# A change to a kernel

A Trainium2 kernel in raw Bass. Each change is traced through the code before it is run; then its result is given, and at the end why.

## The inputs

From the reference program:

~~~python
D_MODEL = 1024
BATCH = 1
SEQ = 256
DEPTH = 1
HEAD_DIM = 64
N_NSA_HEADS = 8
N_NSA_KV = 2
NSA_REP = N_NSA_HEADS // N_NSA_KV
N_FOX_HEADS = 4
N_SB_HEADS = 4
D_NSA = N_NSA_HEADS * HEAD_DIM
D_FOX = N_FOX_HEADS * HEAD_DIM
D_SB = N_SB_HEADS * HEAD_DIM
D_MIX = D_NSA + D_FOX + D_SB
N_NSA_BRANCH = 3
CMP_LEN = 32
CMP_STRIDE = 16
CMP_HIDDEN = 128
SEL_LEN = 64
SEL_TOPK = 16
WINDOW = 512
Q_BLOCK = 128
N_EXPERTS = 32
TOP_K = 4
D_EXPERT = D_MODEL
SWIGLU_LIMIT = 7.0
SWIGLU_ALPHA = 1.702
MOE_BLOCK = 256
DEEPNORM_ALPHA = (2 * DEPTH) ** 0.25
DEEPNORM_BETA = (8 * DEPTH) ** -0.25
LN_EPS = 1e-5
RMS_EPS = 1e-6
NEG_INF = -1e30
FORGET_BIAS_INIT = 3.0
COL_NSA_Q = D_NSA
COL_NSA_KV = N_NSA_BRANCH * 2 * N_NSA_KV * HEAD_DIM
COL_NSA_GATE = N_NSA_BRANCH * N_NSA_HEADS
COL_FOX_QKV = 3 * D_FOX
COL_FOX_F = N_FOX_HEADS
COL_SB_QKV = 3 * D_SB
OFF_NSA_KV = COL_NSA_Q
OFF_NSA_GATE = OFF_NSA_KV + COL_NSA_KV
OFF_FOX_QKV = OFF_NSA_GATE + COL_NSA_GATE
F32 = jnp.float32
~~~

The reference program's inputs, by name, type and shape:

~~~text
x: float32 [1, 256, 1024]
w_in: float32 [1, 1024, 2844]
b_in: float32 [1, 2844]
cmp_pos_k: float32 [1, 32, 64]
cmp_pos_v: float32 [1, 32, 64]
cmp_w1_k: float32 [1, 2048, 128]
cmp_w2_k: float32 [1, 128, 64]
cmp_w1_v: float32 [1, 2048, 128]
cmp_w2_v: float32 [1, 128, 64]
g_out: float32 [1, 1024]
w_out: float32 [1, 1024, 1024]
ln1_g: float32 [1, 1024]
ln1_b: float32 [1, 1024]
router_w: float32 [1, 1024, 32]
router_b: float32 [1, 32]
w_gate_up: float32 [1, 32, 1024, 2048]
b_gate_up: float32 [1, 32, 2048]
w_down: float32 [1, 32, 1024, 1024]
b_down: float32 [1, 32, 1024]
ln2_g: float32 [1, 1024]
ln2_b: float32 [1, 1024]
~~~

## The kernel

This version passes the check below. Parts that the changes do not touch are left out, as marked.

~~~python
from contextlib import ExitStack
import concourse.bass as bass
from concourse import mybir
ALU = mybir.AluOpType
ACT = mybir.ActivationFunctionType
AX = mybir.AxisListType
F32 = mybir.dt.float32
BF16 = mybir.dt.bfloat16
U32 = mybir.dt.uint32
I32 = mybir.dt.int32
P = 128
TOKENS = 256
TB = TOKENS // P
D = 1024
KT = D // P
DH = 64
CMP_LEN, CMP_STRIDE, CMP_BLOCKS = 32, 16, 16
N_EXPERTS = 32
TOP_K = 4
PAIRS = N_EXPERTS // 2
SLOTS = 64
XSLOTS = 32
MAX_EXTRA = (TOKENS - SLOTS) // XSLOTS
EXPERTS_PADDED = N_EXPERTS + 2
GU_CHUNKS = 4
DN_CHUNKS = 4
ALPHA = 2.0 ** 0.25
SCALE = DH ** -0.5
LN_EPS, RMS_EPS = 1e-5, 1e-6
# ... lines 30 to 40 left out
def hybrid_layer(nc, x, w_in, b_in, pos_k, pos_v, w1_k, w2_k, w1_v, w2_v, g_out, w_out, ln1_g, ln1_b,
                 router_w, router_b, w_gu, b_gu, w_dn, b_dn, ln2_g, ln2_b, out):
    with ExitStack() as ctx:
# ... lines 44 to 47 left out
        GU = KT * 2 * D
        WB = sb("WB", 2 * GU + KT * D)
        reg_b, reg_a, reg_dn = WB[:, 0:GU], WB[:, GU:2 * GU], WB[:, 2 * GU:2 * GU + KT * D]
        gu_slot = [reg_a.rearrange("p (k n) -> p k n", k=KT), reg_b.rearrange("p (k n) -> p k n", k=KT)]
        dn_slot = reg_dn.rearrange("p (k n) -> p k n", k=KT)
# ... lines 53 to 65 left out
        def carver(region):
            at = [0]
            def take(cols, **shape):
                a = region[:, at[0]:at[0] + cols]
                at[0] += cols
                if shape:
                    names = " ".join(shape)
                    a = a.rearrange(f"p ({names}) -> p {names}", **shape)
                return a
            return take
        X = sb("X", TB * D)
        x_sb = X[:, :].rearrange("p (b d) -> p b d", b=TB)
# ... lines 78 to 81 left out
        take = carver(S2[:, :])
# ... lines 83 to 88 left out
        take = carver(S2[:, KT * TOKENS:])
# ... lines 90 to 92 left out
        take = carver(S2[:, :])
        xg = take(KT * 2 * SLOTS, k=KT, s=2 * SLOTS)
# ... lines 95 to 97 left out
        actT = take(512, c=4, s=P)
        ysb = take(1024, n=2, d=512)
        actTx = take(256, c=4, s=2 * XSLOTS)
        act_x = yx = take(512)
        xgx = yx[:, 0:KT * XSLOTS].rearrange("p (k s) -> p k s", k=KT)
        CTx = take(TB * P, b=TB, t=P)
        ohwx = take(TB * P, b=TB, s=P)
        ohx = take(TB * XSLOTS, b=TB, s=XSLOTS)
        ohw = take(TB * P, b=TB, s=P)
        CT = take(TB * P, b=TB, t=P)
# ... lines 108 to 114 stand in the diff
        iota_s = take(SLOTS)
        pidx = take(SLOTS)
        posm = take(EXPERTS_PADDED * TB, e=EXPERTS_PADDED, b=TB)
        wts = take(EXPERTS_PADDED * TB, e=EXPERTS_PADDED, b=TB)
        lg = take(TB * N_EXPERTS, b=TB, e=N_EXPERTS)
# ... lines 120 to 122 left out
        st = take(TB * 12 + 4 * TB)
# ... lines 124 to 132 left out
        before = take(2 * P)
# ... lines 134 to 137 left out
        take = carver(reg_b)
# ... lines 139 to 145 left out
        take = carver(reg_b[:, QUARTER:])
# ... lines 147 to 156 left out
        take = carver(reg_b[:, QUARTER:QUARTER + 4096])
# ... lines 158 to 160 left out
        take = carver(reg_b[:, QUARTER + 4096:QUARTER + 4096 + 4 * 288])
# ... lines 162 to 164 left out
        take = carver(reg_b[:, kv2_at:QUARTER])
# ... lines 166 to 169 left out
        take = carver(S2[:, 5888:])
# ... lines 171 to 177 left out
        take = carver(reg_a[:, 0:GU // 2])
# ... lines 179 to 182 left out
        sp = [take(768) for _ in range(2)]
# ... lines 184 to 186 left out
        take = take_b
# ... lines 188 to 191 left out
        mx = [take(4) for _ in range(3)]
        nmx = [take(4) for _ in range(3)]
        sm = [take(4) for _ in range(3)]
        rr = [take(4) for _ in range(3)]
# ... lines 196 to 201 left out
        csm = take(16)
        ones1 = take(1)
        PB = [ctx.enter_context(nc.psum_tensor(f"PB{i}", [P, 512], F32)) for i in range(8)]
        names = """x_in smalls rows_ld rows_ps bv_ld w1ld wo_ld ln_ld ln2_ld bdn_ld bgu_ld cst zer xt_ps xt_sb proj
# ... lines 206 to 214 stand in the diff
        s_dnl = [[sem(f"s_dnl{e}{c}") for c in range(DN_CHUNKS)] for e in range(2)]
        block = ctx.enter_context(nc.Block())
        feat = [("kc", C_KC, 0), ("vc", C_VC, 0), ("ks", C_KS, 1), ("kw", C_KW, 1),
                ("q0", 0, 2), ("q1", 1, 2), ("q2", 2, 2), ("q3", 3, 2),
# ... lines 219 to 254 left out
            def link(ins):
                n[0] += 1
                ins.then_inc(s[name], 1)
                eng.wait_ge(s[name], n[0])
            return link
        @block.sync
        def _(sp_):
            sp = sp_
            sp.dma_start(x_sb, x[0].rearrange("(b p) d -> p b d", p=P)).then_inc(s["x_in"], 16)
# ... lines 264 to 284 left out
            dn_v = w_dn[0].rearrange("e (k p) n -> e p k n", p=P)
            def load_gu(i, par, c):
                kk = KT // GU_CHUNKS
                src = gu_v[2 * i + par] if isinstance(i, int) else gu_v[bass.ds(2 * i + par, 1)].rearrange("e p k n -> (e p) k n")
                sp.dma_start(gu_slot[par][:, kk * c:kk * c + kk, :], src[:, kk * c:kk * c + kk, :]).then_inc(s_gul[par][c], 16)
            def load_dn(i, par, c):
                kk = KT // DN_CHUNKS
                src = dn_v[2 * i + par] if isinstance(i, int) else dn_v[bass.ds(2 * i + par, 1)].rearrange("e p k n -> (e p) k n")
                sp.dma_start(dn_slot[:, kk * c:kk * c + kk, :], src[:, kk * c:kk * c + kk, :]).then_inc(s_dnl[par][c], 16)
# ... lines 294 to 296 left out
            def use_by_extra_blocks(c):
                return sp.snap(sp.snap(xcount, min_val=0, max_val=96) * 4 + (c + 1), min_val=1, max_val=4 * 97)
# ... lines 299 to 310 left out
            for t, src in ((lng, ln1_g), (lnb, ln1_b)):
                sp.dma_start(t, src[0:1, :].broadcast_to([P, D])).then_inc(s["ln_ld"], 16)
# ... lines 313 to 326 left out
            for c in range(DN_CHUNKS):
                load_dn(0, 0, c)
            sp.wait_ge(s["nx_ok"], 1)
            with sp.Fori(0, PAIRS - 1) as i:
                for par in range(2):
                    count_extra_blocks(2 * i + par)
                    for c in range(GU_CHUNKS):
                        xc = use_by_extra_blocks(c)
                        sp.wait_ge(s["guc"], i * (2 * GU_CHUNKS) + (par * GU_CHUNKS + c + 1))
                        sp.wait_ge(s["xguc"], xc)
                        load_gu(i + 1, par, c)
                    for c in range(DN_CHUNKS):
                        xc = use_by_extra_blocks(c)
                        sp.wait_ge(s["dn_used"], i * (2 * DN_CHUNKS) + (par * DN_CHUNKS + c + 1))
# ... lines 341 to 359 stand in the diff
            sel_op = pool.affine_select
            link(pool.memset(ident, 0.0))
            sel_op(out=ident, in_=ident, compare_op=ALU.not_equal, fill=1.0, base=0, pattern=[[-1, P]],
                   channel_multiplier=1).then_inc(s["cst"], 1)
# ... lines 364 to 383 left out
            pool.tensor_scalar(pidx[32:64, :], pidx[32:64, :], -32.0, None, ALU.add).then_inc(s["tables"], 1)
# ... lines 385 to 412 left out
            pool.tensor_scalar(y, x_sb, ALPHA, None, ALU.mult).then_inc(s["xa"], 1)
            for j in range(2):
# ... lines 415 to 417 left out
                pool.tensor_tensor(zm[j], zc[j], strict_add, ALU.add).then_inc(s["zmk"], 1)
# ... lines 419 to 422 left out
            def reciprocal_deviation(n):
                pool.wait_ge(s["lnstat"], n + 1)
                o = 24 + 4 * (n % 2)
# ... lines 426 to 433 stand in the diff
        def _(act):
            link = chain(act, "a_self")
            for dst, src in ((w2sb[:, 0:DH], w2_k[0]), (w2sb[:, DH:2 * DH], w2_v[0]),
                             (rb, router_b[0:1, :].broadcast_to([P, N_EXPERTS]))):
                act.dma_start(dst, src).then_inc(s["smalls"], 16)
            for b in (1, 3):
                act.wait_ge(s["xt_ps"], b + 1)
                act.activation(xT[:, 2 * b:2 * b + 2, :].rearrange("p k t -> p (k t)"), PB[b][:, :], ACT.Copy)\
# ... lines 442 to 479 left out
            def pta(u):
# ... lines 481 to 483 left out
                act.activation(PT[u % 2][:, 0:384], PB[4][:, 0:384], ACT.Copy).then_inc(s["pta"], 1)
            def squares(i):
# ... lines 486 to 494 left out
                act.activation(oT[:, i, :], ps, ACT.Copy, scale=cols[:, G_OUT_COL + i:G_OUT_COL + i + 1]).then_inc(s["oscaled"], 1)
            for t in range(NSA + 3):
                if t < NSA:
                    exps(t)
                if t == 1:
                    act.wait_ge(s["pct"], 1)
                    act.activation(PcT, PB[5][:, 0:256], ACT.Copy).then_inc(s["pct_sb"], 1)
# ... lines 502 to 532 left out
            act.dma_start(bgu[32:32 + N_EXPERTS, 0:D], b_gu[0][:, D:2 * D]).then_inc(s["bgu_ld"], 16)
            for b in range(TB):
                for h in range(2):
                    act.wait_ge(s["x1t"], 2 * b + h + 1)
                    act.activation(x1T[:, 4 * h:4 * h + 4, P * b:P * b + P],
                                   PB[x1t_bank(b, h)][:, :].rearrange("p (k t) -> p k t", k=4), ACT.Copy)\
# ... lines 539 to 546 stand in the diff
            def slots_to_sbuf(h, bank, n):
                act.wait_ge(s["ga"], n)
                act.activation(xg[:, 4 * h:4 * h + 4, :].rearrange("p k s -> p (k s)"), PB[bank][:, :], ACT.Copy)\
                   .then_inc(s["xg_ok"], 1)
# ... lines 551 to 554 left out
            def extra_slots():
                act.reg_add(xcount, xcount, 1)
                xc = act.snap(xcount, min_val=1, max_val=96)
                act.wait_ge(s["xga"], xc)
                act.activation(yx[:, 0:KT * XSLOTS], PB[4][:, 0:KT * XSLOTS], ACT.Copy).then_inc(s["xxg"], 1)
# ... lines 560 to 562 left out
            def extra_act_copy():
                xc = act.snap(xcount, min_val=1, max_val=96)
                act.wait_ge(s["xct"], xc)
                act.activation(CTx[:, :, :].rearrange("p b t -> p (b t)"), PB[7][:, 0:256], ACT.Copy)\
                   .then_inc(s["xctd"], 1)
                act.wait_ge(s["xat"], xc)
                act.activation(actTx[:, :, :].rearrange("p c s -> p (c s)"), PB[6][:, 0:256], ACT.Copy)\
                   .then_inc(s["xactT"], 1)
            def extra_outputs():
                act.wait_ge(s["xdnc"], act.snap(act.snap(xcount, min_val=0, max_val=96) * 4 + DN_CHUNKS, min_val=1, max_val=4 * 97))
                act.activation(yx, PB[6][:, :], ACT.Copy).then_inc(s["xyd"], 1)
            def sigmoid(n):
                act.wait_ge(s["g_ok"], n)
                act.activation(act_sb, gt, ACT.Sigmoid, scale=SWIGLU_ALPHA).then_inc(s["sig"], 1)
            def act_columns(bank, n):
                act.wait_ge(s["at"], n)
                act.activation(actT[:, :, :].rearrange("p c s -> p (c s)"), PB[bank][:, :], ACT.Copy)\
# ... lines 580 to 586 stand in the diff
                act.wait_ge(s["dn_used"], n * DN_CHUNKS)
                act.activation(ysb[64 * e:64 * e + 64, 1, :], PB[7][64:128, :], ACT.Copy).then_inc(s["ysb_ok"], 1)
            def extra_blocks(t):
                n = act.value_load(nx[0:1, t:t + 1] if isinstance(t, int) else nx[0:1, bass.ds(t, 1)], min_val=0,
                                   max_val=MAX_EXTRA)
                with act.If(n > 0):
                    with act.Fori(0, n):
                        extra_slots()
                        extra_sigmoid()
                        extra_act_copy()
# ... lines 597 to 606 stand in the diff
            extra_blocks(0)
            with act.Fori(0, PAIRS - 1) as i:
                sigmoid(2 * i + 2)
                slots_to_sbuf(0, 6, 2 * i + 3)
                slots_to_sbuf(1, 4, 2 * i + 4)
                expert_output(0, 2 * i + 1)
                act_columns(6, 2 * i + 2)
                extra_blocks(2 * i + 1)
                sigmoid(2 * i + 3)
                expert_output(1, 2 * i + 2)
# ... lines 617 to 627 stand in the diff
            def mm(o, l, r, start, stop):
                return mm_(o, l, r, start=start, stop=stop, skip_group_check=True)
            pe.wait_ge(s["x_in"], 16)
            pe.wait_ge(s["cst"], 1)
            for b4 in range(4):
                for k in (2 * b4, 2 * b4 + 1):
                    for b in range(TB):
                        ins = tr(PB[b4][:, (k % 2) * 256 + P * b:(k % 2) * 256 + P * b + P],
                                 x_sb[:, b, P * k:P * k + P], ident)
                ins.then_inc(s["xt_ps"], 1)
            pe.wait_ge(s["rows_ld"], 16 * 8)
            tr(PB[7][:, 0:N_ROWS], rows[0:N_ROWS, :], ident[0:N_ROWS, 0:N_ROWS]).then_inc(s["rows_ps"], 1)
            pe.wait_ge(s["xt_sb"], 4)
            def project(n):
# ... lines 642 to 650 left out
                for k in range(KT):
# ... lines 652 to 660 left out
                    else:
                        c, w_, _, _ = toks[base]
# ... lines 663 to 678 left out
            tr(PB[5][:, 0:64], hx[0:64, :], ident[0:64, 0:64]).then_inc(s["hidt"], 1)
# ... lines 680 to 704 left out
            def transposes(u):
                pe.wait_ge(s["scaled"], u + 1)
                l = L[u % 3]
                for h in range(2):
# ... lines 709 to 716 left out
                    tr(PB[4 + h][:, 256:384], l[:, 384 + 256 * h:512 + 256 * h], ident).then_inc(s["pts"], 1)
# ... lines 718 to 793 left out
            def out_project(n):
                g, b, h = op_order[n]
                bank = PB[op_bank[n]]
# ... lines 797 to 842 left out
            pe.wait_ge(s["foldok"], 1)
            for b in range(TB):
                for h in range(2):
                    pe.wait_ge(s["x1ok"], 2 * b + h + 1)
                    if b == 1 and h == 0:
                        pe.wait_ge(s["ymix"], 12)
                    for k in range(4):
                        ins = tr(PB[x1t_bank(b, h)][:, P * k:P * k + P],
# ... lines 851 to 856 stand in the diff
                for k in range(KT):
                    if k % 4 == 0:
                        pe.wait_ge(s["x1tsb"], 2 * b + k // 4 + 1)
                    q = 32 * (k % 4)
                    ins = mm(PB[b][q:q + 32, 0:P], rw[:, k, :], x1T[:, k, P * b:P * b + P], k < 4, k >= 4)
                ins.then_inc(s["lgp"], 1)
                pe.wait_ge(s["lgc"], b + 1)
                mm(PB[b][:, 256:256 + N_EXPERTS], lgT[:, b, :], fold, True, True).then_inc(s["lgt"], 1)
            pe.wait_ge(s["route"], 1)
# ... lines 866 to 868 left out
            pe.wait_ge(s["route"], 2)
            mm(PB[2][:, 32:64], before[:, 0:P], msk[:, 1, :], False, False)
            mm(PB[2][:, 64:96], before[:, P:256], msk[:, 1, :], False, True).then_inc(s["cntp"], 1)
            acc = lambda b, h: PB[2 * b + h]
            def gather(h, bank):
# ... lines 874 to 877 left out
                ins.then_inc(s["ga"], 1)
            def combine():
                for b in range(TB):
                    for h in range(2):
                        ins = mm(acc(b, h)[:, :], CT[:, b, :], ysb[:, h, :], False, False)
                ins.then_inc(s["comb"], 1)
            def gate_up_chunk(c, e):
                for k in range(2 * c, 2 * c + 2):
                    for n in range(4):
                        ins = mm(PB[4 + n // 2][64 * (n % 2):64 * (n % 2) + 64, :], xg[:, k, 64 * e:64 * e + 64],
                                 gu_slot[e][:, k, 512 * n:512 * n + 512], k == 0, False)
                return ins
# ... lines 890 to 895 left out
            def gate_up_bias(e):
                for n in range(4):
                    r = 32 * (n // 2)
                    ins = mm(PB[4 + n // 2][64 * (n % 2):64 * (n % 2) + 64, :], sel[r:r + 32, e, :],
                             bgu[r:r + 32, 512 * (n % 2):512 * (n % 2) + 512], False, True)
                return ins
# ... lines 902 to 906 left out
            def gate_up(e, loaded, n):
                for c in range(GU_CHUNKS):
                    pe.wait_ge(s_gul[e][c], 16 * loaded)
                    gate_up_chunk(c, e).then_inc(s["guc"], 1)
                pe.wait_ge(s["oht"], n)
                gate_up_bias(e).then_inc(s["gu"], 1)
# ... lines 913 to 925 left out
            def down(e, loaded, n, first=False):
                pe.wait_ge(s["actT"], n)
                if not first:
                    pe.wait_ge(s["ysb_ok"], n)
                    pe.wait_ge(s["ysb_dv"], n - 1)
                for c in range(DN_CHUNKS):
                    pe.wait_ge(s_dnl[e][c], 16 * loaded)
                    down_chunk(c).then_inc(s["dn_used"], 1)
# ... lines 934 to 938 left out
            def weight_transposes():
                for b in range(TB):
                    ins = tr(PB[6][:, P * b:P * b + P], ohw[:, b, :], ident)
                ins.then_inc(s["ct"], 1)
            pe.wait_ge(s["ohs"], 1)
            gather(0, 6)
            gather(1, 7)
            def clear_outputs():
                pe.wait_ge(s["ctxz"], 1)
                pe.wait_ge(s["nx_ok"], 1)
                zeros = CTx[:, 0, :].bitcast(BF16)
                for b in range(TB):
# ... lines 951 to 961 stand in the diff
                pe.reg_add(xcount, xcount, 1)
                xc = pe.snap(xcount, min_val=1, max_val=96)
                pe.wait_ge(s["xoh"], xc)
                for k in range(KT):
                    for b in range(TB):
                        ins = mm(PB[4][:, XSLOTS * k:XSLOTS * k + XSLOTS], x_sb[:, b, P * k:P * k + P], ohx[:, b, :],
                                 k == 0 and b == 0, b == TB - 1)
                ins.then_inc(s["xga"], 1)
                pe.wait_ge(s["xxg"], xc)
            def extra_act_transposes():
                xc = pe.snap(xcount, min_val=1, max_val=96)
                pe.wait_ge(s["xact"], pe.snap(xc + 1, min_val=2, max_val=97))
                for b in range(TB):
                    ins = tr(PB[7][:, P * b:P * b + P], ohwx[:, b, :], ident)
                ins.then_inc(s["xct"], 1)
                for c in range(4):
                    ins = tr(PB[6][:, 64 * c:64 * c + 64], act_x[0:64, P * c:P * c + P], ident[0:64, 0:64])
                ins.then_inc(s["xat"], 1)
            def extra_combine():
                xc = pe.snap(xcount, min_val=1, max_val=96)
                pe.wait_ge(s["xyd"], xc)
                for b in range(TB):
                    for h in range(2):
                        mm(acc(b, h)[:, :], CTx[64 * h:64 * h + 64, b, :], yx[64 * h:64 * h + 64, :], False, False)
            def extra_blocks(e, loaded, t, pb6_copied, copies, outputs_copied):
                count = pe.value_load(nx[0:1, t:t + 1] if isinstance(t, int) else nx[0:1, bass.ds(t, 1)], min_val=0,
                                      max_val=MAX_EXTRA)
                with pe.If(count > 0):
                    with pe.Fori(0, count):
                        extra_gather()
                        pe.wait_ge(s[pb6_copied], copies)
                        for c in range(GU_CHUNKS):
                            extra_gate_up_chunk(c, e).then_inc(s["xguc"], 1)
                        extra_gate_up_bias(e).then_inc(s["xgu"], 1)
                        pe.wait_ge(s["ysb_ok"], outputs_copied + 1)
                        if not (isinstance(outputs_copied, int) and outputs_copied == 0):
                            pe.wait_ge(s["ysb_dv"], outputs_copied)
                        extra_act_transposes()
                        xc = pe.snap(xcount, min_val=1, max_val=96)
                        pe.wait_ge(s["xctd"], xc)
                        pe.wait_ge(s["xactT"], xc)
                        for c in range(DN_CHUNKS):
                            pe.wait_ge(s_dnl[e][c], 16 * loaded)
                            extra_down_chunk(c).then_inc(s["xdnc"], 1)
                        extra_combine()
                pe.nop()
# ... lines 1008 to 1020 stand in the diff
                gate_up(1, i + 1, 2 * i + 2)
                pe.wait_ge(s["ohs"], i + 2)
                pe.wait_ge(s["ct_sb"], i + 1)
# ... lines 1024 to 1026 left out
                down(0, i + 1, 2 * i + 1)
                pe.wait_ge(s["xg_ok"], 2 * i + 4)
                act_transposes(6, 2 * i + 2)
                extra_blocks(1, i + 1, 2 * i + 1, "actT", 2 * i + 2, 2 * i + 1)
                gate_up(0, i + 2, 2 * i + 3)
                down(1, i + 1, 2 * i + 2)
                act_transposes(5, 2 * i + 3)
                weight_transposes()
                pe.wait_ge(s["ysb_ok"], 2 * i + 3)
# ... lines 1036 to 1051 stand in the diff
            ts, tt, stt, cp = dve.tensor_scalar, dve.tensor_tensor, dve.scalar_tensor_tensor, dve.tensor_copy
            dve.wait_ge(s["tables"], 3)
            dve.wait_ge(s["cst"], 1)
            link(tt(fold, ident[:, 0:32], ident[:, 32:64], ALU.add))
            link(tt(fold, fold, ident[:, 64:96], ALU.add))
            tt(fold, fold, ident[:, 96:128], ALU.add).then_inc(s["foldok"], 1)
            for r in range(4):
                for g in range(2):
                    stt(alibi[:, 2 * r + g, :], dist, slope(4 * g + r), causal, ALU.mult, ALU.add)
            for b in (0, 2):
                dve.wait_ge(s["xt_ps"], b + 1)
                cp(xT[:, 2 * b:2 * b + 2, :].rearrange("p k t -> p (k t)"), PB[b][:, :]).then_inc(s["xt_sb"], 1)
            dve.wait_ge(s["rows_ps"], 1)
            cp(cols, PB[7][:, 0:N_ROWS]).then_inc(s["kvp_ok"], 1)
# ... lines 1066 to 1068 left out
            def evict(n):
# ... lines 1070 to 1076 left out
                if base in toks:
                    c, w, at, _ = toks[base]
# ... lines 1079 to 1100 left out
            ts(gs, V[:, :, V_GATE:V_GATE + 24], -80.0, None, ALU.max).then_inc(s["g_in"], 1)
# ... lines 1102 to 1105 left out
            tt(hu[0:64, :], h2[0:64, :], hx[0:64, :], ALU.mult).then_inc(s["hid_dve"], 1)
            dve.wait_ge(s["hid_act"], 1)
            stt(hx[0:64, :], hu[0:64, :], 1.0, hx[0:64, :], ALU.add, ALU.mult).then_inc(s["hid_dve"], 1)
# ... lines 1109 to 1128 left out
            tt(VCZ, PB[7][:, 0:DH].unsqueeze(1).broadcast_to([P, 8, DH]),
               vmask.unsqueeze(2).broadcast_to([P, 8, DH]), ALU.mult).then_inc(s["kcv_sb"], 1)
# ... lines 1131 to 1135 left out
            tt(Lc3, Lc3, cmx.unsqueeze(2).broadcast_to([P, 16, 16]), ALU.subtract).then_inc(s["cexp_in"], 1)
            evict(11)
            def compressed_probabilities():
# ... lines 1139 to 1146 left out
                tt(Lc3, Lc3, csm.unsqueeze(2).broadcast_to([P, 16, 16]), ALU.mult).then_inc(s["pc"], 1)
            def ttr(u):
# ... lines 1149 to 1161 left out
                ts(nmx[u % 3], m, -1.0, None, ALU.mult).then_inc(s["ttr"], 1)
# ... lines 1163 to 1175 left out
            def ptb(u):
# ... lines 1177 to 1179 left out
                cp(PT[u % 2][:, 384:768], PB[5][:, 0:384]).then_inc(s["ptb"], 1)
            def add_square(i):
                kind, r = o_order[i]
                if r > 0:
                    dve.wait_ge(s["oscaled"], i + 1)
                    a = ssq[:, {"nsa": 0, "fox": 1, "sb": 2}[kind], :]
                    tt(a, a, sq, ALU.add).then_inc(s["ssq_acc"], 1)
                    dve.wait_ge(s["ssq_acc"], sum(1 for _, q in o_order[:i + 1] if q > 0))
            for t in range(NSA + 3):
# ... lines 1189 to 1200 left out
                if t == 7:
# ... lines 1202 to 1204 left out
                    for b in range(TB):
                        cp(lfb[:, b, :, :], lf[:, b, :].unsqueeze(2).broadcast_to([P, 4, P])).then_inc(s["logf"], 1)
                if t == NSA + 1:
                    dve.wait_ge(s["clq"], 1)
                    cp(ncq.rearrange("p b h -> p (b h)"), PB[3][:, 0:8]).then_inc(s["clq_sb"], 1)
# ... lines 1210 to 1218 left out
            def copy_sb_scores(j):
                dve.wait_ge(s["zs"], j + 1)
                cp(zc[j][:, 512:768], PB[0][:, 0:256])
                cp(zc[j][:, 0:512], PB[1][:, :]).then_inc(s["zcp"], 1)
            def softplus(j):
# ... lines 1224 to 1226 left out
                tt(sp[j], sp[j], strict_01, ALU.mult).then_inc(s["spm"], 1)
            def sb_exponent(j):
                dve.wait_ge(s["incl"], j + 1)
                tt(zm[j][:, 512:768], zm[j][:, 512:768], PB[2 * j][:, 0:256], ALU.add)
                tt(zm[j][:, 0:512], zm[j][:, 0:512], PB[2 * j + 1][:, :], ALU.add).then_inc(s["arg"], 1)
# ... lines 1232 to 1245 left out
            def mean_square(g):
                dve.wait_ge(s["ssqm"], 2 * g + 2)
                ts(rms[:, 2 * g:2 * g + 2], PB[0][:, 2 * g:2 * g + 2], 1.0 / (512, 256, 256)[g], RMS_EPS, ALU.mult,
                   ALU.add).then_inc(s["rms_in"], 1)
# ... lines 1250 to 1259 left out
            dve.wait_ge(s["xa"], 1)
# ... lines 1261 to 1270 left out
            def half_stats(v, b, h):
                return dve.bn_stats(st[:, 12 * b + 6 * h:12 * b + 6 * h + 6], v[:, b, 512 * h:512 * h + 512])
            def norm(v, b, n, g, bt, dst, loaded):
                o = 24 + 4 * b
                link(dve.bn_aggr(st[:, o:o + 2], st[:, 12 * b:12 * b + 12]))
                ts(st[:, o + 1:o + 2], st[:, o + 1:o + 2], LN_EPS, None, ALU.add).then_inc(s["lnstat"], 1)
                dve.wait_ge(s[loaded], 48 if loaded == "ln_ld" else 32)
                for h in range(2):
                    c = slice(512 * h, 512 * h + 512)
                    ins = stt(v[:, b, c], v[:, b, c], st[:, o:o + 1], g[:, c], ALU.subtract, ALU.mult)
                link(ins)
                dve.wait_ge(s["lnp"], n)
                for h in range(2):
                    c = slice(512 * h, 512 * h + 512)
                    yield stt(dst[:, b, c], v[:, b, c], st[:, o + 2:o + 3], bt[:, c], ALU.mult, ALU.add)
            for b in range(TB):
# ... lines 1287 to 1293 left out
                for ins in norm(y, b, b + 1, lng, lnb, x_sb, "ln_ld"):
                    ins.then_inc(s["x1ok"], 1)
            def route(b):
# ... lines 1297 to 1303 left out
                dve.tensor_reduce(msk[:, b, :], oh4[:, b, :, :], AX.X, ALU.add).then_inc(s["route"], 1)
                ts(lg[:, b, :], lg[:, b, :], m8[:, b, 0:1], None, ALU.subtract).then_inc(s["ract"], 1)
            dve.wait_ge(s["x1ok"], 2 * TB)
            route(0)
            dve.memset(CTx, 0.0).then_inc(s["ctxz"], 1)
# ... lines 1309 to 1313 left out
            dve.wait_ge(s["cntp"], 1)
            dve.wait_ge(s["route"], 2)
            pm = posm[:, 0:N_EXPERTS, :].rearrange("p e b -> p b e")
            link(stt(pm, PB[2][:, 0:2 * N_EXPERTS].rearrange("p (b e) -> p b e", b=TB), -NOT_ROUTED, msk, ALU.add, ALU.mult))
            ts(pm, pm, NOT_ROUTED, None, ALU.add).then_inc(s["routed"], 1)
            dve.wait_ge(s["routed"], 1)
            tt(oh.rearrange("p b (e s) -> p b e s", e=2), iota_s.unsqueeze(1).unsqueeze(1).broadcast_to([P, TB, 2, SLOTS]),
               posm[:, 0:2, :].rearrange("p e b -> p b e").unsqueeze(3).broadcast_to([P, TB, 2, SLOTS]), ALU.is_equal)\
                .then_inc(s["ohs"], 1)
# ... lines 1323 to 1325 left out
            for j in range(1, MAX_EXTRA):
                dst = nx[:, 0:N_EXPERTS] if j == MAX_EXTRA - 1 else n_sum[j % 2]
                ins = stt(dst, count, float(SLOTS + XSLOTS * j), n_sum[(j - 1) % 2], ALU.is_gt, ALU.add)
                if j < MAX_EXTRA - 1:
                    link(ins)
            ins.then_inc(s["nx_ok"], 1)
            for b in range(TB):
                dve.wait_ge(s["rsum"], b + 1)
                link(dve.tensor_tensor_reduce(lg[:, b, :], lg[:, b, :], msk[:, b, :], 1.0, 0.0, ALU.mult, ALU.add,
                                              row1[:, b:b + 1]))
                link(dve.reciprocal(row1[:, b:b + 1], row1[:, b:b + 1]))
                link(ts(lg[:, b, :], lg[:, b, :], row1[:, b:b + 1], None, ALU.mult))
                ins = cp(wts[:, 0:N_EXPERTS, b], lg[:, b, :])
# ... lines 1339 to 1345 stand in the diff
                for e in range(2):
                    for b in range(TB):
                        pc, wc = curp[:, 2 * e + b:2 * e + b + 1], curw[:, 2 * e + b:2 * e + b + 1]
                        ts(oh[:, b, 64 * e:64 * e + 64], iota_s, pc, None, ALU.is_equal)
                        ins = ts(ohw[:, b, 64 * e:64 * e + 64], iota_s, pc, wc, ALU.is_equal, ALU.mult)
                ins.then_inc(s["ohs"], 1)
            def expert_rows(e):
                ts(sel[:, e, :], pidx, ecnt[:, e:e + 1], None, ALU.is_equal).then_inc(s["oht"], 1)
            def next_expert_rows(e, n):
                ts(ecnt[:, e:e + 1], ecnt[:, e:e + 1], 2.0, None, ALU.add).then_inc(s["cse"], 1)
                dve.wait_ge(s["cse"], n)
# ... lines 1357 to 1361 left out
            ins.then_inc(s["xact"], 1)
            expert_rows(0)
            expert_rows(1)
            def activations(gate, up, rows, a, g_ok, clip, upg, sig, done, count):
                g, u, a = gt[0:rows, :], ut[0:rows, :], a[0:rows, :]
                ts(g, gate, LIMIT, None, ALU.min).then_inc(s[g_ok], 1)
                ts(u, up, LIMIT, -LIMIT, ALU.min, ALU.max).then_inc(s[clip], 1)
                dve.wait_ge(s[clip], count)
                stt(u, u, 1.0, g, ALU.add, ALU.mult).then_inc(s[upg], 1)
                dve.wait_ge(s[upg], count)
                dve.wait_ge(s[sig], count)
                tt(a, u, a, ALU.mult).then_inc(s[done], 1)
# ... lines 1374 to 1377 left out
            def extra_one_hots():
                dve.reg_add(xcount, xcount, 1)
                xc = dve.snap(xcount, min_val=1, max_val=96)
                earlier = dve.snap(xc * 4, min_val=4, max_val=4 * 96)
                dve.wait_ge(s["xin"], dve.snap(xexperts, min_val=1, max_val=N_EXPERTS))
                dve.wait_ge(s["xdnc"], earlier)
                ts(curx, curx, -float(XSLOTS), None, ALU.add).then_inc(s["xcur"], 1)
                dve.wait_ge(s["xcur"], xc)
# ... lines 1386 to 1391 left out
            def extra_activations(E1):
                xc = dve.snap(xcount, min_val=1, max_val=96)
                dve.wait_ge(s["act"], E1)
                dve.wait_ge(s["xact"], xc)
                dve.wait_ge(s["xgu"], xc)
                activations(PB[6][0:64, :], PB[6][64:128, :], 2 * XSLOTS, act_x, "xgok", "xclip", "xupg", "xsig", "xact", xc)
            def expert_activations(n):
                dve.wait_ge(s["gu"], n)
                activations(PB[4][:, :], PB[5][:, :], P, act_sb, "g_ok", "clip", "upg", "sig", "act", n)
            def expert_output(e, n):
                dve.wait_ge(s["dn_used"], n * DN_CHUNKS)
                cp(ysb[64 * e:64 * e + 64, 0, :], PB[7][0:64, :]).then_inc(s["ysb_dv"], 1)
            def extra_blocks(t, activations_done):
                at = (lambda a: a[:, t:t + 1, :]) if isinstance(t, int) else (lambda a: a[:, bass.ds(t, 1), :])
                n = dve.value_load(nx[0:1, t:t + 1] if isinstance(t, int) else nx[0:1, bass.ds(t, 1)], min_val=0,
                                   max_val=MAX_EXTRA)
                with dve.If(n > 0):
                    ts(curx, at(posm).rearrange("p e b -> p (e b)"), -float(SLOTS - XSLOTS), None, ALU.add)
                    cp(xw, at(wts).rearrange("p e b -> p (e b)")).then_inc(s["xin"], 1)
                    dve.reg_add(xexperts, xexperts, 1)
                    with dve.Fori(0, n):
                        extra_one_hots()
                        extra_activations(activations_done)
                dve.nop()
            def next_one_hots(i):
                cp(curp, posm[:, 2:4, :].rearrange("p e b -> p (e b)") if isinstance(i, int) else
                   posm[:, bass.ds(2 * i + 2, 2), :].rearrange("p e b -> p (e b)"))
                cp(curw, wts[:, 2:4, :].rearrange("p e b -> p (e b)") if isinstance(i, int) else
                   wts[:, bass.ds(2 * i + 2, 2), :].rearrange("p e b -> p (e b)")).then_inc(s["cur"], 1)
                dve.wait_ge(s["cur"], i + 1)
                dve.wait_ge(s["ct"], i + 1)
                dve.wait_ge(s["ga"], 2 * i + 2)
                one_hots(1)
            expert_activations(1)
            extra_blocks(0, 1)
            next_one_hots(0)
            with dve.Fori(0, PAIRS - 1) as i:
                expert_activations(2 * i + 2)
                next_expert_rows(0, 2 * i + 1)
                expert_output(0, 2 * i + 1)
                extra_blocks(2 * i + 1, 2 * i + 2)
                expert_activations(2 * i + 3)
                next_expert_rows(1, 2 * i + 2)
# ... lines 1435 to 1455 stand in the diff
_OUTS = [((1, 256, 1024), 'float32')]
def kernel(**inputs):
    import numpy as _np
    import concourse.bacc as _bacc
# ... lines 1460 to 1467 left out
    for i, (shape, dtype) in enumerate(_OUTS):
# ... lines 1469 to 1473 left out
~~~

## The check

Each version is built for the chip and then run in the instruction-level simulator with its race detector on. The run must end, and the outputs must be finite and agree with the reference within bounds. A version can fail by a data race, a semaphore race, a deadlock, NaN or inf, wrong values, a read of memory that it has not written, or a refusal by the build. The simulator fills memory that was never written with NaN and refuses most reads of bytes that still belong to an earlier tile.

## Change 1, to the kernel above

~~~diff
--- before.py
+++ after.py
@@ -108,7 +108,14 @@
         oh = take(TB * P, b=TB, s=P)
         sel = take(2 * SLOTS, e=2, s=SLOTS)
         yf = S2[:, 0:TB * D].rearrange("p (b d) -> p b d", b=TB)
-        fg, fb = reg_a[:, 0:D], reg_a[:, D:2 * D]
+        take = carver(reg_a)
+        fg, fb = take(D), take(D)
+        b_rows = take(512)
+        y_last = [take(512) for _ in range(3)]
+        CT_last = take(4 * P, e=2, b=TB, t=P)
+        ohw_last = take(4 * P, e=2, b=TB, s=P)
+        x_scale = take(P)
+        w_rows = take(P)
         K = sb("K", 1202)
         take = carver(K[:, :])
         ident = take(P)
@@ -206,9 +213,9 @@
         ev_dve ev_act kvp_ok g_in g_exp hid hid_dve hid_act hidt hidt_sb kcv kcv_sb csc cexp_in cexp pc pct
         pct_sb logf lf_act clq clq_sb fb_ps fb_ok tables masks sc ttr exp scaled pts pta ptb pv oscaled
         ssq_acc zs zcp sps zmk spm incl arg aexp ssqm rms_in rms_p op ymix lnstat lnp x1ok x1t x1tsb lgt
-        route ract rsum cntp routed xin ysb_ok ysb_dv clip upg cur cse xclip xupg xcur wt_ps xa ohs oht ga
+        route ract rsum cntp routed xin ysb_ok ysb_dv clip upg cur cse xclip xupg xcur xa ohs oht ga
         xg_ok guc g_ok sig act at actT dn_used ct ct_sb comb xoh xga xxg xct xctd xgu gu xguc xdnc xgok xsig
-        xact xat xactT xyd fout outd v_self a_self p_self lgp lgc foldok nx_ok wts_ok ctxz ysbz ctz""".split()
+        xact xat xactT xyd fout outd v_self a_self p_self lgp lgc foldok nx_ok wts_ok ctxz """.split()
         s = {n: sem("s_" + n) for n in names}
         s_win = [sem(f"s_win{i}") for i in range(len(W_IN_GROUPS))]
         s_gul = [[sem(f"s_gul{e}{c}") for c in range(GU_CHUNKS)] for e in range(2)]
@@ -341,19 +348,26 @@
                         sp.wait_ge(s["xdnc"], xc)
                         load_dn(i + par, 1 - par, c)
             count_extra_blocks(N_EXPERTS - 2)
-            for c in range(DN_CHUNKS):
-                xc = use_by_extra_blocks(c)
-                sp.wait_ge(s["dn_used"], (N_EXPERTS - 2) * DN_CHUNKS + c + 1)
-                sp.wait_ge(s["xdnc"], xc)
-                load_dn(PAIRS - 1, 1, c)
+            kk = KT // DN_CHUNKS
+            for h in range(2):
+                for c in range(DN_CHUNKS):
+                    if h == 0:
+                        xc = use_by_extra_blocks(c)
+                        sp.wait_ge(s["dn_used"], (N_EXPERTS - 2) * DN_CHUNKS + c + 1)
+                        sp.wait_ge(s["xdnc"], xc)
+                    sp.dma_start(dn_slot[:, kk * c:kk * c + kk, 512 * h:512 * h + 512],
+                                 dn_v[N_EXPERTS - 1, :, kk * c:kk * c + kk, 512 * h:512 * h + 512])\
+                      .then_inc(s_dnl[1][c], 16)
             sp.wait_ge(s["guc"], (N_EXPERTS - 1) * GU_CHUNKS)
             sp.wait_ge(s["xguc"], use_by_extra_blocks(GU_CHUNKS - 1))
             for t, src in ((fg, ln2_g), (fb, ln2_b)):
                 sp.dma_start(t, src[0:1, :].broadcast_to([P, D])).then_inc(s["ln2_ld"], 16)
             for b in range(TB):
-                sp.wait_ge(s["fout"], b + 1)
-                sp.dma_start(out[0, P * b:P * b + P, :], yf[:, b, :]).then_inc(s["outd"], 16)
-            sp.wait_ge(s["outd"], 16 * TB)
+                for h in range(2):
+                    sp.wait_ge(s["fout"], 2 * b + h + 1)
+                    sp.dma_start(out[0, P * b:P * b + P, 512 * h:512 * h + 512], yf[:, b, 512 * h:512 * h + 512])\
+                      .then_inc(s["outd"], 16)
+            sp.wait_ge(s["outd"], 16 * 2 * TB)
         @block.gpsimd
         def _(pool):
             link = chain(pool, "p_self")
@@ -426,8 +440,6 @@
                 pool.tensor_tensor(st[:, o + 2:o + 3], st[:, o + 1:o + 2], half[:, 0:1], ALU.pow).then_inc(s["lnp"], 1)
             for b in range(TB):
                 reciprocal_deviation(b)
-            pool.wait_ge(s["x1ok"], 2 * TB)
-            pool.memset(ysb, 0.0).then_inc(s["ysbz"], 1)
             for b in range(TB):
                 reciprocal_deviation(TB + b)
         @block.scalar
@@ -539,8 +551,6 @@
                        .then_inc(s["x1tsb"], 1)
                 act.wait_ge(s["lgp"], b + 1)
                 act.activation(lgT[:, b, :], PB[b][:, 0:P], ACT.Copy).then_inc(s["lgc"], 1)
-            act.wait_ge(s["ysbz"], 1)
-            act.dma_start(ysb[0:N_EXPERTS, :, :], b_dn[0].rearrange("e (h d) -> e h d", h=2)).then_inc(s["bdn_ld"], 16)
             for b in range(TB):
                 act.wait_ge(s["ract"], b + 1)
                 act.activation(lg[:, b, :], lg[:, b, :], ACT.Exp).then_inc(s["rsum"], 1)
@@ -580,7 +590,8 @@
                    .then_inc(s["actT"], 1)
             def combine_weights(n):
                 act.wait_ge(s["ct"], n)
-                act.wait_ge(s["comb"], n)
+                if not (isinstance(n, int) and n == 1):
+                    act.wait_ge(s["comb"], n - 1)
                 act.activation(CT[:, :, :].rearrange("p b t -> p (b t)"), PB[6][:, 0:256], ACT.Copy)\
                    .then_inc(s["ct_sb"], 1)
             def expert_output(e, n):
@@ -597,10 +608,6 @@
                         extra_outputs()
                 act.nop()
             sigmoid(1)
-            act.wait_ge(s["wt_ps"], 1)
-            act.wait_ge(s["ctz"], 1)
-            act.activation(CT[0:N_EXPERTS, :, :].rearrange("p b t -> p (b t)"), PB[7][0:N_EXPERTS, 0:256],
-                           ACT.Copy).then_inc(s["ysb_ok"], 1)
             act_columns(5, 1)
             combine_weights(1)
             act.wait_ge(s["nx_ok"], 1)
@@ -617,11 +624,23 @@
                 act_columns(5, 2 * i + 3)
                 combine_weights(i + 2)
                 extra_blocks(2 * i + 2)
+            act.wait_ge(s["guc"], (N_EXPERTS - 1) * GU_CHUNKS)
+            for j in range(4):
+                act.dma_start(b_rows[32 * j:32 * j + 32, :], b_dn[0][:, 512 * (j % 2):512 * (j % 2) + 512])\
+                   .then_inc(s["bdn_ld"], 16)
+            act.wait_ge(s["ct"], PAIRS + 1)
+            act.activation(w_rows, PB[7][:, 0:P], ACT.Copy).then_inc(s["ct_sb"], 1)
+            act.activation(CT_last[:, :, :, :].rearrange("p e b t -> p (e b t)"), PB[6][:, :], ACT.Copy)\
+               .then_inc(s["ct_sb"], 1)
+            def last_output(n, bank, used):
+                act.wait_ge(s["dn_used"], used)
+                act.activation(y_last[n][:, 256:512], PB[bank][:, 256:512], ACT.Copy).then_inc(s["ysb_ok"], 1)
             sigmoid(N_EXPERTS)
-            expert_output(0, N_EXPERTS - 1)
+            last_output(0, 7, (N_EXPERTS - 1) * DN_CHUNKS)
             act_columns(6, N_EXPERTS)
             extra_blocks(N_EXPERTS - 1)
-            expert_output(1, N_EXPERTS)
+            last_output(1, 5, N_EXPERTS * DN_CHUNKS)
+            last_output(2, 7, (N_EXPERTS + 1) * DN_CHUNKS)
         @block.tensor
         def _(pe):
             mm_, tr = pe.matmul, pe.transpose
@@ -851,6 +870,8 @@
                                  x_sb[:, b, P * (4 * h + k):P * (4 * h + k) + P], ident)
                         if k < 2:
                             ins.then_inc(s[("xguc", "xdnc")[k]], 1)
+                        if b == h == 0 and k == 2:
+                            ins.then_inc(s["ysb_ok"], 1)
                     ins.then_inc(s["x1t"], 1)
                 if b == 0:
                     pe.wait_ge(s["ymix"], 11)
@@ -951,11 +972,6 @@
                     for h in range(2):
                         for q in range(2):
                             mm(acc(b, h)[:, 256 * q:256 * q + 256], zeros[:, 0:P], zeros[:, 0:256], q == 0, False)
-            def expert_weight_transposes():
-                pe.wait_ge(s["wts_ok"], 1)
-                for b in range(TB):
-                    ins = tr(PB[7][0:N_EXPERTS, P * b:P * b + P], lg[:, b, :], ident)
-                ins.then_inc(s["wt_ps"], 1)
             xcount = pe.alloc_register("pe_extra_blocks")
             pe.reg_mov(xcount, 0)
             def extra_gather():
@@ -1008,13 +1024,9 @@
             pe.wait_ge(s["xg_ok"], 2)
             pe.wait_ge(s["bgu_ld"], 32)
             gate_up(0, 1, 1)
-            expert_weight_transposes()
             clear_outputs()
             act_transposes(5, 1)
             weight_transposes()
-            pe.wait_ge(s["ysb_ok"], 1)
-            pe.wait_ge(s["bdn_ld"], 16)
-            combine()
             extra_blocks(0, 1, 0, "ct_sb", 1, 0)
             with pe.Fori(0, PAIRS - 1) as i:
                 pe.wait_ge(s["actT"], 2 * i + 1)
@@ -1036,16 +1048,62 @@
                 pe.wait_ge(s["ysb_dv"], 2 * i + 2)
                 combine()
                 extra_blocks(0, i + 2, 2 * i + 2, "ct_sb", i + 2, 2 * i + 2)
+            def last_weight_transposes():
+                pe.wait_ge(s["ohs"], PAIRS + 2)
+                pe.wait_ge(s["ct_sb"], PAIRS)
+                for e in range(2):
+                    for b in range(TB):
+                        tr(PB[6][:, 256 * e + P * b:256 * e + P * b + P], ohw_last[:, e, b, :], ident)
+                for j in range(4):
+                    ins = mm(PB[7][32 * j:32 * j + 32, 0:P], lg[:, j // 2, :], ident, True, True)
+                ins.then_inc(s["ct"], 1)
+            def residual():
+                for b in range(TB):
+                    for h in range(2):
+                        mm(acc(b, h)[:, :], x_scale, x_sb[:, b, 512 * h:512 * h + 512], False, False)
+            def down_biases():
+                pe.wait_ge(s["bdn_ld"], 64)
+                pe.wait_ge(s["ct_sb"], PAIRS + 1)
+                for j in range(4):
+                    mm(acc(j // 2, j % 2)[:, :], w_rows[32 * j:32 * j + 32, :], b_rows[32 * j:32 * j + 32, :], False, False)
+            def last_down_chunk(h, bank, c):
+                pe.wait_ge(s_dnl[1][c], 16 * (PAIRS + h))
+                for k in range(2 * c, 2 * c + 2):
+                    r = 64 * (k % 2)
+                    ins = mm(PB[bank][r:r + 64, :], actT[:, k % 4, 64 * (k // 4):64 * (k // 4) + 64],
+                             dn_slot[:, k, 512 * h:512 * h + 512], k < 2, k >= KT - 2)
+                ins.then_inc(s["dn_used"], 1)
+            def last_combine(h):
+                pe.wait_ge(s["ysb_ok"], N_EXPERTS + 1 + h)
+                pe.wait_ge(s["ysb_dv"], N_EXPERTS + h)
+                for b in range(TB):
+                    mm(acc(b, h)[:, :], CT_last[:, 1, b, :], y_last[1 + h], False, h == 1).then_inc(s["comb"], 1)
             pe.wait_ge(s["actT"], N_EXPERTS - 1)
-            gate_up(1, PAIRS, N_EXPERTS)
-            pe.wait_ge(s["ct_sb"], PAIRS)
+            beside = (last_weight_transposes, residual, down_biases)
+            for c in range(GU_CHUNKS):
+                pe.wait_ge(s_gul[1][c], 16 * PAIRS)
+                gate_up_chunk(c, 1).then_inc(s["guc"], 1)
+                if c < len(beside):
+                    beside[c]()
+            pe.wait_ge(s["oht"], N_EXPERTS)
+            gate_up_bias(1).then_inc(s["gu"], 1)
             down(0, PAIRS, N_EXPERTS - 1)
+            pe.wait_ge(s["ct_sb"], PAIRS + 2)
             act_transposes(6, N_EXPERTS)
-            extra_blocks(1, PAIRS, N_EXPERTS - 1, "actT", N_EXPERTS, N_EXPERTS - 1)
-            down(1, PAIRS, N_EXPERTS)
-            pe.wait_ge(s["ysb_ok"], N_EXPERTS + 1)
-            pe.wait_ge(s["ysb_dv"], N_EXPERTS)
-            combine()
+            extra_blocks(1, PAIRS + 1, N_EXPERTS - 1, "actT", N_EXPERTS, N_EXPERTS - 1)
+            pe.wait_ge(s["ysb_ok"], N_EXPERTS)
+            pe.wait_ge(s["ysb_dv"], N_EXPERTS - 1)
+            for b in range(TB):
+                for h in range(2):
+                    mm(acc(b, h)[:, :], CT_last[64 * h:64 * h + 64, 0, b, :], y_last[0][64 * h:64 * h + 64, :], False, False)
+            pe.wait_ge(s["actT"], N_EXPERTS)
+            for c in range(DN_CHUNKS):
+                last_down_chunk(0, 5, c)
+            for c in range(DN_CHUNKS - 1):
+                last_down_chunk(1, 7, c)
+            last_combine(0)
+            last_down_chunk(1, 7, DN_CHUNKS - 1)
+            last_combine(1)
         @block.vector
         def _(dve):
             link = chain(dve, "v_self")
@@ -1339,7 +1397,6 @@
                 if b == 0:
                     link(ins)
             ins.then_inc(s["wts_ok"], 1)
-            dve.memset(CT, 0.0).then_inc(s["ctz"], 1)
             dve.wait_ge(s["wts_ok"], 1)
             def one_hots(step):
                 ins = None
@@ -1435,21 +1492,42 @@
                 expert_output(1, 2 * i + 2)
                 extra_blocks(2 * i + 2, 2 * i + 3)
                 next_one_hots(i + 1)
+            for e in range(2):
+                for b in range(TB):
+                    for j in range(2):
+                        t = N_EXPERTS - 2 + e
+                        ts(ohw_last[:, e, b, 64 * j:64 * j + 64], iota_s, posm[:, t, b:b + 1], wts[:, t, b:b + 1],
+                           ALU.is_equal, ALU.mult)
+            ts(x_scale, ident, ALPHA, None, ALU.mult).then_inc(s["ohs"], 1)
+            def last_output(n, bank, used):
+                dve.wait_ge(s["dn_used"], used)
+                cp(y_last[n][:, 0:256], PB[bank][:, 0:256]).then_inc(s["ysb_dv"], 1)
             expert_activations(N_EXPERTS)
-            expert_output(0, N_EXPERTS - 1)
+            last_output(0, 7, (N_EXPERTS - 1) * DN_CHUNKS)
             extra_blocks(N_EXPERTS - 1, N_EXPERTS)
-            expert_output(1, N_EXPERTS)
-            dve.wait_ge(s["comb"], PAIRS + 1)
+            last_output(1, 5, N_EXPERTS * DN_CHUNKS)
+            def last_stats(b, h):
+                dve.wait_ge(s["comb"], PAIRS + 2 * h + b)
+                return dve.bn_stats(st[:, 12 * b + 6 * h:12 * b + 6 * h + 6], PB[2 * b + h][:, :])
             for b in range(TB):
+                last_stats(b, 0)
+            last_output(2, 7, (N_EXPERTS + 1) * DN_CHUNKS)
+            for b in range(TB):
+                o = 24 + 4 * b
+                link(last_stats(b, 1))
+                link(dve.bn_aggr(st[:, o:o + 2], st[:, 12 * b:12 * b + 12]))
+                ts(st[:, o + 1:o + 2], st[:, o + 1:o + 2], LN_EPS, None, ALU.add).then_inc(s["lnstat"], 1)
+            dve.wait_ge(s["ln2_ld"], 32)
+            for b in range(TB):
+                o = 24 + 4 * b
                 for h in range(2):
-                    ins = stt(yf[:, b, 512 * h:512 * h + 512], x_sb[:, b, 512 * h:512 * h + 512], ALPHA,
-                              PB[2 * b + h][:, :], ALU.mult, ALU.add)
+                    c = slice(512 * h, 512 * h + 512)
+                    ins = stt(yf[:, b, c], PB[2 * b + h][:, :], st[:, o:o + 1], fg[:, c], ALU.subtract, ALU.mult)
                 link(ins)
-                half_stats(yf, b, 0)
-                link(half_stats(yf, b, 1))
-                for h, ins in enumerate(norm(yf, b, TB + b + 1, fg, fb, yf, "ln2_ld")):
-                    if h == 1:
-                        ins.then_inc(s["fout"], 1)
+                dve.wait_ge(s["lnp"], TB + b + 1)
+                for h in range(2):
+                    c = slice(512 * h, 512 * h + 512)
+                    stt(yf[:, b, c], yf[:, b, c], st[:, o + 2:o + 3], fb[:, c], ALU.mult, ALU.add).then_inc(s["fout"], 1)
     return nc
 _INS = ['x', 'w_in', 'b_in', 'cmp_pos_k', 'cmp_pos_v', 'cmp_w1_k', 'cmp_w2_k', 'cmp_w1_v', 'cmp_w2_v', 'g_out', 'w_out',
         'ln1_g', 'ln1_b', 'router_w', 'router_b', 'w_gate_up', 'b_gate_up', 'w_down', 'b_down', 'ln2_g', 'ln2_b']
~~~

### Trace

1. The diff in order.
 - `reg_a` is carved into `fg`, `fb`, `b_rows`, `y_last`, `CT_last`, `ohw_last`, `x_scale`, `w_rows`, all over `gu_slot[0]`.
 - Semaphores `wt_ps`, `ysbz`, `ctz` go.
 - SP loads the last down matrix in eight DMAs, halves `h` by chunks `c`, on `s_dnl[1][c]`; output goes out in four pieces on `fout`/`outd`.
 - Pool loses the `ysb` memset; ACT loses the bias load into `ysb` and the copy into `CT`; `combine_weights` waits for `comb` n-1.
 - ACT gains bias loads, copies of PB6 and PB7, and `last_output`.
 - PE gives the first `ysb_ok`, loses the first `combine()`, and gains the tail with PB5, PB6, PB7 and `acc`.
 - DVE loses `memset(CT)`, builds `ohw_last` and `x_scale`, and normalises straight from PB0 to PB3.

2. Space: `reg_a` has `GU` = 16384 columns. The new tiles take 2048 + 512 + 1536 + 512 + 512 + 128 + 128 = 5376. They fit.

3. Does anything read `ysb` or `CT` unwritten? The first `combine()` now follows `expert_output(0, 1)` and `expert_output(1, 2)`, which fill rows 0-63 and 64-127 of both halves. It waits for `ysb_ok` 3 and `ysb_dv` 2. `CT` is fully written by `combine_weights(1)`. That closes the removed memsets.

4. `comb`: loop trip i gives i+1. `combine_weights(i + 2)` waits for i+1, the last reader of the old `CT`. Trip 0 needs 1 and trip 14 needs 15; PE issues `weight_transposes` before that combine, so there is no cycle. After the loop `comb` is 15. The four tail increments give 16, 17, 18, 19; `PAIRS + 2 * h + b` asks for 16, 17, then 18, 19, matching banks PB0, PB2, PB1, PB3.

5. `ysb_ok`: PE gives 1 during the x1 transposes, before ACT can produce any. The loop brings it to 31, and `last_output` gives 32, 33, 34. PE waits for 32, 33, 34. `ysb_dv` goes 30, then 31, 32, 33, with matching waits. PB7 before `down(0, 1, 1)` was last read under `xg_ok` 2, which PE waits for. Closed.

6. Who may still read `gu_slot[0]` when its tenants arrive? Its last normal use ends at `guc` = 4 + 15·8 = 124. ACT waits for 124 before `b_rows`, but not for `xguc`. Its own `extra_blocks(30)` comes earlier and waits for `xdnc`, which follows those extra gate-up matmuls. DVE has passed `ct` 16 and, for extras, `xgu`. SP waits for both. Closed.

7. `ohs`: 1 at first, 2 after `next_one_hots(0)`, 17 after trip 14, 18 with `x_scale`. PE waits for `PAIRS + 2` = 18. `ct` goes from 16 to 17, and ACT waits for 17. `ct_sb` becomes 17 (`w_rows`, PB7) and 18 (`CT_last`, PB6). `down_biases` waits for 17 before `down` overwrites PB7; PE waits for 18 before `act_transposes(6, ...)`. `bdn_ld` reaches 4·16 = 64. None of these waits forms a cycle: ACT's copies need only the PE transposes, whose one-hots DVE makes before `expert_activations(32)`.

8. Arithmetic. `mm(PB[7][32j...], lg[:, j // 2, :], ident)` gives weights as rows for block j//2, and `b_rows` holds half j%2, so `acc(j // 2, j % 2)` is right. `x_scale` is ALPHA times the identity, adding the residual once. For expert 30, rows 0-63 and 64-127 of `y_last[0]` are halves 0 and 1, picked by `64 * h`. For expert 31, the row halves hold sums over even and odd k, and the duplicated rows of `CT_last` add them. Each row half starts at k < 2, in its own quadrants.

9. `last_output`: ACT reads `PB[bank][:, 256:512]` while DVE reads `PB[bank][:, 0:256]`. Both wait only for the same `dn_used`, and both cover all 128 partitions; the old `expert_output` used partitions 0-63 and 64-127. The Trainium skill's PSUM page says two engines on one bank and quadrant collide, reads against reads included. This is a real chip hazard. As a memory race it is two reads with no write, so whether the detector reports it is not shown.

10. `s_dnl[1][c]`: the loop gives one load per trip, i = 0 to 14, so it stands at 240. The tail issues, for h = 0, c = 0..3, loads after `dn_used` 121..124. Then for h = 1 it issues four more with no wait:
 `.then_inc(s_dnl[1][c], 16)`.
 The final value is 272.

11. The reader is `pe.wait_ge(s_dnl[1][c], 16 * (PAIRS + h))`: 256 for h = 0, 272 for h = 1. When PE waits for 256, can increments of the h = 1 load help reach it? Between the two DMAs on one semaphore SP waits for nothing: c = 3 of h = 0 is followed directly by c = 0 to 3 of h = 1. So for c = 3 both loads can be in flight, say 10 increments from h = 0 and 6 from h = 1 making 256.

12. Does queue order close it? The Trainium skill's DMA page states that completion is not FIFO per issuing engine, and that two in-flight DMAs sharing a semaphore can let an intermediate wait pass before the first has landed. Nothing makes SP wait for 256 before the h = 1 loads. `dn_used` 124 concerns the previous expert only. PE could then read columns 0-511 of `dn_slot` still being written. The extra block for expert 31 waits for `PAIRS + 1`, which is the full total and safe, but it runs only if that expert has extras.

13. Of the other shared DMA semaphores here, `bdn_ld` 64, `ln2_ld` 32 and `outd` 64 are waited for at their totals. The wait at 256 is an intermediate one.

14. Output tail: `fout` is 1 to 4 in order of b and h. `yf` overlays S2, whose PE readers end before `comb` 19. `st` writes are linked before use, and `lnp` 3 and 4 match `TB + b + 1`. Closed.

15. Forecast: the intermediate wait at 256 on a semaphore fed by two unordered loads exists on every schedule, so a semaphore race is the likeliest report. The shared-bank reads of step 9 come second, as a bank conflict. A pass needs the checker to accept both same-queue DMA counting and parallel reads.

Verdict before the run: it fails with a semaphore race (chance of passing: 27 in 100).

### Result

The version failed with a data race.

~~~text
PsumBankConflict: PSUM bank conflict (core 0): Activation READ(PB7) and the earlier DVE READ(PB7) both use PSUM bank 7, partitions 0-31, and nothing orders them: the earlier instruction is DVE instruction #754 and engine Activation is only synchronized with DVE instructions through #750.
Prior Instruction I-3451 : DVE TensorCopy wait:S[s_dn_used]>=124 out=[dt.float32@WB_set+18944:[[40960, 128], [1, 256]]] in=[dt.float32@PB7_set:[[512, 128], [1, 256]]]  update:S[s_ysb_dv]++1
Current Instruction I-941 : ACT Activation wait:S[s_dn_used]>=124 out=[dt.float32@WB_set+19200:[[40960, 128], [1, 256]]] in=[dt.float32@PB7_set+256:[[512, 128], [1, 256]], 0, 1, 0] func=ActivationFunctionType.Copy  update:S[s_ysb_ok]++1
~~~

## Trying a fix

Step 9 found this fault: the message pairs DVE #754 with Activation I-941 on PB7, both behind `s_dn_used` 124. A repair must give the engines disjoint quadrants in all three `last_output` copies. Steps 10 to 12 name a separate hazard, `s_dnl[1][c]` at 256, also mended.

~~~diff
--- before.py
+++ after.py
@@ -356,4 +356,6 @@
                         sp.wait_ge(s["dn_used"], (N_EXPERTS - 2) * DN_CHUNKS + c + 1)
                         sp.wait_ge(s["xdnc"], xc)
+                    else:
+                        sp.wait_ge(s_dnl[1][c], 16 * PAIRS)
                     sp.dma_start(dn_slot[:, kk * c:kk * c + kk, 512 * h:512 * h + 512],
                                  dn_v[N_EXPERTS - 1, :, kk * c:kk * c + kk, 512 * h:512 * h + 512])\
@@ -635,5 +637,5 @@
             def last_output(n, bank, used):
                 act.wait_ge(s["dn_used"], used)
-                act.activation(y_last[n][:, 256:512], PB[bank][:, 256:512], ACT.Copy).then_inc(s["ysb_ok"], 1)
+                act.activation(y_last[n][64:128, :], PB[bank][64:128, :], ACT.Copy).then_inc(s["ysb_ok"], 1)
             sigmoid(N_EXPERTS)
             last_output(0, 7, (N_EXPERTS - 1) * DN_CHUNKS)
@@ -1502,5 +1504,5 @@
             def last_output(n, bank, used):
                 dve.wait_ge(s["dn_used"], used)
-                cp(y_last[n][:, 0:256], PB[bank][:, 0:256]).then_inc(s["ysb_dv"], 1)
+                cp(y_last[n][0:64, :], PB[bank][0:64, :]).then_inc(s["ysb_dv"], 1)
             expert_activations(N_EXPERTS)
             last_output(0, 7, (N_EXPERTS - 1) * DN_CHUNKS)
~~~

DVE now reads partitions 0-63 and ACT 64-127, the split of the passing `expert_output`; every reader of `y_last` waits for both counts, so all of it is written. Each `h == 1` load follows the full 256 of its chunk, and totals stay at 272. SP's new wait needs only its own earlier load, so no cycle appears. The tail beyond PB7's first copy had not been checked, and another fault there is the main risk. Chance of passing: 82 in 100.

The patched version passed the check.

The run confirms that the three hunks together pass; the patched version was not run on a chip. No run tested the SP wait alone, so its need for the check is not proven. The patch cures the bank fault and keeps the column-wise loads. SP's wait gives up an overlap: a chunk's second-half load starts only after its first half has landed, although only the shared counter needs that order. Disjoint quadrants are not the only possible repair, as the try's "must" suggests: a wait that orders one engine's copy after the other's would also remove the conflict.

## Why change 1 failed

The deciding rule, given by the message and by the Trainium skill's PSUM page, is that two engines may not use one bank and 32-partition quadrant together, reads included; disjoint columns do not help. Before the change, `expert_output` also released both engines on one `dn_used` value, but DVE read `PB[7][0:64, :]` and ACT `PB[7][64:128, :]`. On a chip the page measured `PSUM_COLLISION` and mostly wrong data.

The trace in hindsight. Step 9 held the right pair and rule but left open whether the detector reports two reads. The result settles it: such a pair counts as a data race. The simultaneous release needs no unusual timing and, in PE's order, comes before the wait of 256 for the last expert's down weights. Step 15 ranked this fault second, and the semaphore race that it put first was not the report. Step 5 is incomplete: if expert 0 has extra blocks, ACT's `CTx` copy reads PB7 after `xg_ok` 2. PE waits for that copy's `xctd`, so the step's conclusion stands.

The counts of steps 10 to 13 are right, and the rule cited in step 12 makes the early 256 a chip hazard. Step 11's "Between the two DMAs on one semaphore SP waits for nothing" holds for c = 3 only: for c = 0 to 2, SP waits on `dn_used` and `xdnc` in between. Neither shows that the first-half load has landed, so the hazard covers all four chunks. No run shows the checker's report of it. An increment that a wait did not count is safe when it is ordered after that wait, or after the increments that the wait counted. The patched version supplies the second: SP waits for 256 on `s_dnl[1][c]` before it issues the load that raises it to 272.

To carry over. When two of TensorE, ScalarE and VectorE use one PSUM bank and nothing orders them, check that their partition ranges lie in different 32-partition quadrants. Without such an order, a split by columns within one quadrant of a bank is a conflict even when both only read.
